# A change to a kernel

A Trainium2 kernel in raw Bass. Each change is traced through the code before it is run; then its result is given, and at the end why.

## The inputs

From the reference program:

~~~python
D_MODEL = 1024
BATCH = 1
SEQ = 1024
DEPTH = 1
HEAD_DIM = D_MODEL // 16
ATTN_HEADS = 6
ATTN_WIDTH = ATTN_HEADS * HEAD_DIM
ATTN_PATTERNS = ((128, 1), (512, 4), (2048, 16))
HEADS_PER_PATTERN = ATTN_HEADS // len(ATTN_PATTERNS)
CONV_GROUPS = 4
CONV_WIDTH = CONV_GROUPS * HEAD_DIM
CONV_TAPS = 31
LRU_HEADS = 6
LRU_WIDTH = LRU_HEADS * HEAD_DIM
LRU_CONV_TAPS = 4
LRU_C = 8.0
MIX_WIDTH = ATTN_WIDTH + CONV_WIDTH + LRU_WIDTH
D_FF = 4 * D_MODEL
RMS_EPS = 1e-6
LN_EPS = 1e-5
Q0 = 0
K0 = Q0 + ATTN_WIDTH
V0 = K0 + ATTN_WIDTH
CA0 = V0 + ATTN_WIDTH
CG0 = CA0 + CONV_WIDTH
LG0 = CG0 + CONV_WIDTH
LX0 = LG0 + LRU_WIDTH
IN_COLS = LX0 + LRU_WIDTH
DEPTH_2 = 2
N_META = 16
POOL_WIDTH = D_MODEL // 2
POOL_WINDOWS = (2, 4, 8, 16)
POOL_GROUPS = len(POOL_WINDOWS)
POOL_GROUP_DIM = POOL_WIDTH // POOL_GROUPS
N_HEADS = 8
QK_NOPE_DIM = 64
QK_ROPE_DIM = 32
QK_HEAD_DIM = QK_NOPE_DIM + QK_ROPE_DIM
V_HEAD_DIM = 64
MLA_WIDTH = N_HEADS * V_HEAD_DIM
KV_LORA_RANK = 256
def setup_inputs(seed=0):
    out = dict(first_inputs(seed))
    for name, value in second_inputs(seed + 1).items():
        if name != "x":
            out[name + "_2"] = value
    return out
def setup_inputs(seed=0):
    import zlib
    import numpy as np
    out = dict(_drawn_inputs(seed))
    spreads = {}
    factors = {'norm1_g': 5.015,
     'conv_dw_b': 4.877,
     'conv_ln_g': 7.251,
     'conv_ln_b': 8.0,
     'lru_ba': 8.0,
     'lru_bx': 8.0,
     'norm2_g': 3.235,
     'final_g': 2.85,
     'meta_tokens_2': 4.621,
     'norm_gain_2': 8.0,
     'pool_scale_2': 8.0,
     'q_a_norm_gain_2': 8.0,
     'kv_a_norm_gain_2': 8.0,
     'w_q_b_2': 2.707,
     'q_norm_gain_2': 8.0,
     'k_norm_gain_2': 8.0}
    for name, (base, spread) in spreads.items():
        noise = np.random.default_rng([zlib.crc32(name.encode()), seed]).standard_normal(out[name].shape)
        drawn = base * np.exp(spread * noise) if base else spread * noise
        out[name] = __import__('jax').numpy.asarray(drawn.astype(out[name].dtype))
    for name, factor in factors.items():
        out[name] = (out[name] * factor).astype(out[name].dtype)
    return out
~~~

## The kernel

This version passes the check below. Parts that the changes do not touch are left out, as marked.

~~~python
from contextlib import ExitStack
import numpy as np
import concourse.bass as bass
from concourse import mybir
F32 = mybir.dt.float32
F32R = mybir.dt.float32r
I32 = mybir.dt.int32
ALU = mybir.AluOpType
ACT = mybir.ActivationFunctionType
AX = mybir.AxisListType.X
P = 128
DM = 1024
KC = DM // P
T1 = 1024
META = 16
T2 = T1 + META
TP = 1044
TB = -(-TP // P)
# ... lines 19 to 24 stand in the diff
ATTN_HEADS, HD = 6, 64
PATTERNS = ((128, 1), (512, 4), (2048, 16))
CONV_TAPS, LRU_TAPS = 31, 4
DFF = 4096
FG = 4
GROUPS = DFF // P // FG
MH, NOPE, ROPE, VD = 8, 64, 32, 64
# ... lines 32 to 34 left out
UW = 1024
PARAM_COLS = {}
def _columns():
    at = 0
# ... lines 39 to 43 left out
        PARAM_COLS[name] = at
        at += n
    return at
NPARAM = _columns()
# ... lines 48 to 76 left out
    def step(self, k=1):
        self.n += k
    def value(self, back=0):
        n = self.n - back
        return n if self.reg is None else self.reg * self.per + n
    def wait(self, eng, back=0):
        if self.reg is None and self.n - back <= 0:
            return
        eng.wait_ge(self.sem, self.value(back))
class Loop:
    def __init__(self, reg, times, counts):
        self.times, self.counts = times, counts
        for c, per in counts:
            c.reg, c.per, c.start = reg, per, c.n
    def end(self):
        for c, per in self.counts:
            assert c.n - c.start == per, (c.sem, c.n - c.start, per)
            c.reg, c.n = None, c.start + per * self.times
UNITS_Z = 19
Z_BEFORE = 10
# ... lines 97 to 100 left out
def build(nc, xT, metaT, pos, params, consts, bands, lru_w, wstream, outT):
    with ExitStack() as ctx:
        def sem(name):
            return ctx.enter_context(nc.semaphore(name))
        start = -(-nc.sbuf_base // 64) * 64
        at = [start]
        def place(name, cols, dt=F32, offset=None):
# ... lines 108 to 113 left out
        X_, _ = place("residual", KC * TP)
# ... lines 115 to 119 left out
        C_, _ = place("shape_consts", NCONST)
        V_, _ = place("params", NPARAM)
        S_, _ = place("small", 64)
# ... lines 123 to 127 left out
        X, Ah, Al = chunks(X_, KC, TP), chunks(Ah_, KC, TP), chunks(Al_, KC, TP)
        Wraw, Wh, Wl = chunks(Wraw_, 2, UW), chunks(Wh_, 2, UW), chunks(Wl_, 2, UW)
        R, F, G = chunks(R_, NR, RW), chunks(F_, 8, RW), chunks(G_, 8, RW)
        ident, ones = C_[:, 0:128], C_[:, 128:256]
        ones96 = C_[:, 256:384]
        def param(name, i=0, rows=slice(0, P)):
            c = PARAM_COLS[name] + i
            return V_[rows, c:c + 1]
        PRING = 6
        QP = 3 * P
# ... lines 138 to 170 left out
        ENDS = [max(n for n in range(NB) if BLOCKS[n][0] == pc) for pc in range(NQP)]
# ... lines 172 to 201 left out
        acc = ctx.enter_context(nc.psum_tensor("acc", [P, 2, 3, 512], F32))
        aux = ctx.enter_context(nc.psum_tensor("aux", [P, 2, 512], F32))
        acc_q, acc_n = acc[:, 0, 0, :], acc[:, 0, 2, :]
        acc_s, acc_r = (acc[:, 1, 0, :], acc[:, 1, 1, :]), (acc[:, 0, 1, :], acc[:, 1, 2, :])
        spill_x = nc.dram_tensor("spill_x", (P, KC * TP), F32, kind="Internal").ap()
        spill_m = nc.dram_tensor("spill_m", (P, KC * TP), F32, kind="Internal").ap()
        spill_t = nc.dram_tensor("spill_t", (P, TP), F32, kind="Internal").ap()
        spill_g = nc.dram_tensor("spill_g", (P, KC * TP), F32, kind="Internal").ap()
        sems = {}
        for name in tuple(f"x_in{j}" for j in range(KC)) + tuple(f"reload{j}" for j in range(KC)) + (
# ... lines 212 to 225 left out
            "rough_ready", "rough_max", "max_ready", "max_turned", "max_row",
# ... lines 227 to 238 stand in the diff
                ("norm", 1, 0, 3), ("norm", 1, 3, 8), ("norm", 2, 0, 8)),
# ... lines 240 to 243 left out
        def acc_view(s, pieces, rows=slice(0, P)):
# ... lines 245 to 281 left out
                    pool.wait_ge(sems["unit_done"], n - 1)
# ... lines 283 to 289 left out
                        pool.wait_ge(sems["unit_done"], i * 2 + (s - 1))
# ... lines 291 to 313 left out
        def _(pe):
# ... lines 315 to 320 left out
            def take(s):
                free[s].wait(pe)
                free[s].step()
            def take_aux(s):
                aux_free[s].wait(pe)
                aux_free[s].step()
# ... lines 327 to 354 left out
            def wide_two(pieces, arrive, ws):
                for s in range(2):
                    unit.step()
                    unit_hi.step()
                    take(s)
                for k in range(KC):
                    pe.wait_ge(arrive[0], arrive[1] + k + 1)
                    for s in range(2):
                        if k == 0:
                            pe.wait_ge(unit.sem, unit.value(1 - s))
                        ins = chunk_products(s, ws[s], 0, k, k, P, Ah, Al, pieces, k == 0, k == KC - 1)
                        if k == KC - 1:
                            ins.then_inc(sems["unit_done"], 1)
# ... lines 368 to 383 left out
                        ins.then_inc(sems["unit_done"], 1)
            def wide_last(ks, ws):
                for s, i in led_pair():
# ... lines 387 to 391 left out
                    if i == KC - 1:
                        ins.then_inc(sems["unit_done"], 1)
                    elif s == 1:
                        ins.then_inc(sems["a_used"], 1)
            def next_unit():
                unit.step()
                unit_hi.step()
                pe.wait_ge(unit_hi.sem, unit_hi.value())
            def await_low():
                pe.wait_ge(unit.sem, unit.value())
# ... lines 402 to 462 stand in the diff
                pe.wait_ge(sems["sum_ready"], c["sum_ready"].value())
                n, w = pieces
                for p in range(n):
                    ins = nc.tensor.matmul(acc[:, s, p, 0:w], ones, squares[:, p * w:p * w + w],
                                           start=True, stop=True)
                ins.then_inc(ready[s], 1)
# ... lines 469 to 471 left out
            wide_two(PIECES1, (sems["a_ready"], a0), (0, 1))
            with pe.Fori(0, Z_BEFORE // 2 - 1) as i:
                loop = Loop(i, Z_BEFORE // 2 - 1, [(unit, 2), (unit_hi, 2), (free[0], 1), (free[1], 1)])
# ... lines 475 to 518 left out
            for g in range(3):
# ... lines 520 to 526 left out
                for j in range(2):
                    for b in range(2):
                        scores(g, j, b)
                    for b in range(2):
# ... lines 531 to 554 left out
                        ins.then_inc(ready[b], 1)
                        c["to_pe"].step()
                        pe.wait_ge(sems["to_pe"], c["to_pe"].value())
                        take_aux(0)
                        nc.tensor.matmul(aux[64 * j:64 * j + 64, 0, :], ones[:, 0:64], DG[:, 0:512],
                                         start=True, stop=True).then_inc(aux_ready[0], 1)
# ... lines 561 to 572 stand in the diff
                        if j == 0 and s == 0:
                            c["f_ready"].step(FG)
# ... lines 575 to 587 stand in the diff
                u = [ws0]
# ... lines 589 to 602 stand in the diff
                    c["f_ready"].step()
                    pe.wait_ge(sems["f_ready"], c["f_ready"].value())
                    matrix(j % 2, w, j * 128, [j], P, G, G[:, 4:8, :], PIECES2, None,
                           None if j < 3 else sems["unit_done"])
# ... lines 607 to 616 left out
                               None if s == 0 else sems["unit_done"])
# ... lines 618 to 639 left out
                            pe.wait_ge(sems["a_ready"], a_count + j + 1)
# ... lines 641 to 654 left out
                            pe.wait_ge(sems["a_ready"], a_count + j + 3)
# ... lines 656 to 819 left out
                for j in range(4):
                    next_unit()
                    w = ws()
                    for s in range(2):
                        if j == 0 and s == 0:
                            c["f_ready"].step(4)
                        matrix(s, w, s * 512, range(4), P, Fy[0], Fy[1], PIECES2,
                               c["f_ready"] if j == 0 and s == 0 else None,
                               None if s == 0 else sems["unit_done"])
                wide_led(PIECES2, (sems["a_ready"], a_count), (ws(), ws()))
                for j in range(2, KC - 2):
                    wide(j % 2, ws(), PIECES2)
                if l == LAYERS - 1:
# ... lines 833 to 839 stand in the diff
        def _(act):
            c = counts()
            free = (c["free0"], c["free1"])
            ready = (c["ready0"], c["ready1"])
            aux_free = (c["aux_free0"], c["aux_free1"])
            aux_ready = (c["aux_ready0"], c["aux_ready1"])
            unit = c["unit_done"]
            def do(ins, name="act_step"):
                ins.then_inc(sems[name], 1)
                c[name].step()
            def after(name="act_step"):
                c[name].wait(act)
            def await_unit(s):
                unit.step()
                act.wait_ge(unit.sem, unit.value())
            def await_ready(s):
                ready[s].step()
                act.wait_ge(ready[s].sem, ready[s].value())
            def release(ins, s):
                do(ins, f"free{s}")
            def copy(out, in_, scale=1.0):
                return nc.scalar.activation(out, in_, ACT.Copy, scale=scale)
# ... lines 862 to 869 left out
            def norm_scale(width, pieces, s, rs, dim, n):
                await_ready(s)
                release(nc.scalar.activation(cut(rs, pieces), acc_view(s, pieces), ACT.Ln,
                                             scale=1.0 / dim, bias=eps_col(1e-6, P)), s)
                after(f"free{s}")
                do(nc.scalar.activation(rs[:, 0:width], rs[:, 0:width], ACT.Exp, scale=-0.5), "rs_ready")
            def norm_stats(src, n, width, pieces, s, slots, rs, dim, eps, arrive):
                for j in range(n):
# ... lines 878 to 893 stand in the diff
                                c["piece_free"].step()
# ... lines 895 to 916 stand in the diff
            for j in range(KC):
                act.dma_start(X[:, j, META:T2], xT[P * j:P * j + P, :]).then_inc(sems[f"x_in{j}"], 16)
# ... lines 919 to 921 left out
            act.wait_ge(sems["to_act"], c["to_act"].value())
# ... lines 923 to 930 left out
            def recurrent_gates(j):
                if j:
                    c["to_act"].step()
                    act.wait_ge(sems["to_act"], c["to_act"].value())
                await_ready(0)
                release(nc.scalar.activation(cut(X[:, 0, :], PIECES1), acc_view(0, PIECES1), ACT.Sigmoid,
                                             bias=param("lbx", j)), 0)
# ... lines 938 to 943 left out
                act.wait_ge(sems["to_act"], c["to_act"].value())
# ... lines 945 to 948 left out
                act.wait_ge(sems["to_act"], c["to_act"].value())
# ... lines 950 to 997 left out
                act.wait_ge(sems["to_act"], c["to_act"].value())
                do(nc.scalar.activation(R[:, 2 + j, 0:T1], X[:, 2 + j, 0:T1], ACT.Sigmoid), "to_dve")
            log_and_exp()
            act.wait_ge(sems["a_ready"], 8 + 3)
# ... lines 1002 to 1015 left out
                        act.wait_ge(sems["to_act"], c["to_act"].value())
# ... lines 1017 to 1047 left out
            act.wait_ge(sems["to_act"], c["to_act"].value())
# ... lines 1049 to 1053 left out
            act.wait_ge(sems["to_act"], c["to_act"].value())
# ... lines 1055 to 1062 left out
            for j in range(KC - 2):
                updated(j % 2)
                square(X[:, j, META:T2], j, [t[:, 0:T1] for t in SQ])
                if j == 4:
                    c["to_act"].step()
                    act.wait_ge(sems["to_act"], c["to_act"].value())
                    do(nc.scalar.activation(R[:, 16, 0:TP], R[:, 16, 0:TP], ACT.Sin))
                    after()
                    rot = slice(ROPE, 2 * ROPE)
                    do(nc.scalar.activation(R[rot, 16, 0:TP], R[rot, 17, 0:TP], ACT.Sin,
                                            scale=param("sign", 0, rot)))
# ... lines 1074 to 1123 stand in the diff
                                            ACT.Sigmoid), "to_dve")
# ... lines 1125 to 1291 left out
                for j in range(4):
                    unit.step()
# ... lines 1294 to 1300 stand in the diff
                if last:
                    for j in range(KC):
                        updated(j % 2)
                        act.dma_start(outT[P * j:P * j + P, :], X[:, j, META:T2]).then_inc(sems["stored"], 16)
                    act.wait_ge(sems["stored"], 16 * KC)
        @block.vector
        def _(dve):
            c = counts()
            free = (c["free0"], c["free1"])
            ready = (c["ready0"], c["ready1"])
            aux_free = (c["aux_free0"], c["aux_free1"])
# ... lines 1312 to 1314 left out
            def do(ins, name="dve_step"):
                ins.then_inc(sems[name], 1)
                c[name].step()
                c[name].wait(dve)
            def await_unit():
                unit.step()
                dve.wait_ge(unit.sem, unit.value())
            def await_ready(s):
                ready[s].step()
                dve.wait_ge(ready[s].sem, ready[s].value())
            def await_free(s):
                free[s].step()
                free[s].wait(dve)
            def from_act():
                c["to_dve"].step()
                dve.wait_ge(sems["to_dve"], c["to_dve"].value())
# ... lines 1331 to 1371 stand in the diff
            def add_square(j, n, slots, cols, last="sum_ready"):
                c["sq_ready"].step()
                if j == 0:
                    return
                dve.wait_ge(sems["sq_ready"], c["sq_ready"].value())
                total = slots[0][:, cols]
                do(vec.tensor_tensor(total, total, slots[1 + j % 2][:, cols], ALU.add),
                   last if j == n - 1 else "sq_free" if j <= n - 3 else "dve_step")
            def normalise(n, src, gain, rs, y, width):
                c["rs_ready"].step()
                dve.wait_ge(sems["rs_ready"], c["rs_ready"].value())
                for j in range(n):
                    do(vec.scalar_tensor_tensor(y[:, 0:width], src(j), param(gain, j), rs[:, 0:width],
                                                ALU.mult, ALU.mult))
# ... lines 1386 to 1391 stand in the diff
            from_act()
            do(vec.tensor_tensor(S_[:, 9:12], S_[:, 9:12], S_[:, 6:9], ALU.add))
            do(vec.tensor_scalar_mul(S_[:, 9:12], S_[:, 9:12], 8.0))
# ... lines 1395 to 1438 left out
                do(vec.tensor_scalar(X[:, 1, full], X[:, 7, full], S_[:, 9 + j:10 + j], None, ALU.mult), "to_act")
# ... lines 1440 to 1476 left out
            dve.wait_ge(sems["rs_ready"], c["rs_ready"].value())
# ... lines 1478 to 1558 left out
            do(vec.tensor_tensor(top, top, R[:, 5, full], ALU.add), "to_act")
# ... lines 1560 to 1564 left out
            def add_to_residual(j, s, pieces, c0, width):
                x = X[:, j, c0:c0 + width].rearrange("p (a b) -> p a b", a=pieces[0])
                do(vec.tensor_tensor(x, acc_view(s, pieces), x, ALU.add), f"free{s}")
# ... lines 1568 to 1588 left out
                do(vec.tensor_scalar(cs, ang, pi, -pi, ALU.min, ALU.max), "to_act")
            dve.wait_ge(sems["xre_in"], 16)
            for j in range(KC - 2):
                await_unit()
# ... lines 1593 to 1599 left out
# ... lines 1600 to 1614 stand in the diff
                    else:
# ... lines 1616 to 1646 stand in the diff
                    u = R[:, g, :]
                    bufs = (X_[:, 4 * TP:4 * TP + 1060], X_[:, 6 * TP:6 * TP + 1060])
                    cur, first = u, 0
# ... lines 1650 to 1694 left out
                dve.wait_ge(sems["t_in"], 16 * (l + 1))
# ... lines 1696 to 1715 left out
                    dve.wait_ge(sems["rs_ready"], c["rs_ready"].value())
# ... lines 1717 to 1735 left out
                do(vec.tensor_copy(S_[:, 40:41], S_[:, 60:61]), "to_act")
# ... lines 1737 to 1848 left out
                do(vec.tensor_copy(S_[:, 40:41], S_[:, 60:61]), "to_act")
                for j in range(2, 4):
                    split(X[:, j, :], Fy[0][:, j, wide], Fy[1][:, j, wide], "f_ready")
                do(vec.tensor_copy(S_[:, 40:41], S_[:, 60:61]), "to_act")
# ... lines 1853 to 1862 left out
                    do(vec.tensor_tensor(y, y, X[:, j, :], ALU.add), "to_act")
# ... lines 1864 to 1882 left out
        at = 0
# ... lines 1884 to 1894 left out
    cols = [cg, cg + P, ca, ca + P] + [lx + P * j for j in range(3)] + [lg + P * j for j in range(3)]
# ... lines 1896 to 1902 left out
    up, down = rows(w["w_up"][0]), rows(w["w_down"][0])
# ... lines 1904 to 2009 left out
~~~

## The check

Each version is built for the chip and then run in the instruction-level simulator with its race detector on. The run must end, and the outputs must be finite and agree with the reference within bounds. A version can fail by a data race, a semaphore race, a deadlock, NaN or inf, wrong values, a read of memory that it has not written, or a refusal by the build. The simulator fills memory that was never written with NaN and refuses most reads of bytes that still belong to an earlier tile. The race detector takes semaphore waits and drains, with what follows from them, as order. Queue order serves between TensorE's matmuls and transposes, except in the row-tile case below; on another engine it does not order a compute instruction's write after an earlier compute instruction's read, whatever the distance. It also counts as data races, when nothing orders them, two engines on one PSUM bank and 32-partition quadrant, reads included; two matmuls from different row tiles of one tiling mode into one bank and quadrant; and two Pool instructions in which different Q7 cores both read or both write the same 16 partitions, the cores being counted from each operand's start partition. A wait on an engine's compute instruction covers its earlier compute instructions. Most reads of SBUF or PSUM bytes last written under another tensor's name are refused, padding included.

## Change 1, to the kernel above

~~~diff
--- before.py
+++ after.py
@@ -19,6 +19,13 @@
 LAYERS = 2
 PIECES1 = (2, 512)
 PIECES2 = (3, 348)
+CUTS1 = (META, META + 512, T2)
+CUTS2 = (0, 348, 696, TP)
+CUTS_MID = (META, 348, 696, T2)
+def own_columns(p, cuts):
+    off = META if cuts == CUTS1 else 0
+    return cuts[p] - off, cuts[p + 1] - off
+EPS = 1e-6
 RW = 1060
 NR = 19
 NEG = -1e30
@@ -227,12 +234,16 @@
             "s_ready", "p_in",
             "piece_done", "piece_free", "piece_squared", "piece_total", "piece_summed", "piece_scale",
             "piece_y", "piece_hi", "piece_lo",
+            "gain_squared", "gain_root", "meta_squared", "meta_summed", "meta_scale", "weighed", "plain",
+            "weighed_free", "plain_free", "x1_squared", "x1_total", "x1_summed", "x1_scale", "x1_done",
             "pv_done", "pv_ready0", "pv_ready1", "inv_ready", "inv_used", "av_free0", "av_free1",
         ):
             sems[name] = sem(name)
         block = ctx.enter_context(nc.Block())
         SQ = (R[:, 8, :], R[:, 9, :], R[:, 12, :])
         SQL = ((R[:, 6, :], R[:, 3, :], R[:, 2, :]), (R[:, 7, :], R[:, 1, :], R[:, 0, :]))
+        SPILL_ORDER = (2, 4, 5, 6, 7, 0, 1, 3)
+        SPILLED = (16 * KC, 16 * KC + 16)
         NORM_ORDER = {
             2: (("add", 0), ("norm", 0, 0, 4), ("add", 1), ("norm", 0, 4, 6), ("norm", 0, 6, 8), ("norm", 1, 0, 8)),
             3: (("add", 0), ("norm", 0, 0, 3), ("add", 1), ("norm", 0, 3, 5), ("norm", 0, 5, 8), ("add", 2),
@@ -402,61 +413,106 @@
             def wide(s, ws, pieces, arrive=None, ks=range(KC), m=P):
                 next_unit()
                 matrix(s, ws, 0, ks, m, Ah, Al, pieces, arrive, sems["unit_done"])
-            def sum_piece(p, w):
+            def sum_piece(p, cuts):
+                a, b = own_columns(p, cuts)
                 c["piece_total"].step()
                 pe.wait_ge(sems["piece_total"], c["piece_total"].value())
                 if p >= 2:
                     pe.wait_ge(sems["piece_scale"], c["piece_total"].value() - 2)
-                nc.tensor.matmul(aux[:, p % 2, 0:w], ones, R[:, 8, p * w:p * w + w], start=True,
+                nc.tensor.matmul(aux[:, p % 2, 0:b - a], ones, R[:, 8, a:b], start=True,
                                  stop=True).then_inc(sems["piece_summed"], 1)
-            def piece_products(s, ws, p, w, k, first, end):
-                for t, (wt, x) in enumerate(((Wh, Ah), (Wh, Al), (Wl, Ah))):
+            def piece_products(s, ws, p, w, k, first, end, parts=(0, 1, 2)):
+                pairs = ((Wh, Ah), (Wh, Al), (Wl, Ah))
+                for t in parts:
+                    wt, x = pairs[t]
                     ins = nc.tensor.matmul(acc[:, s, p, 0:w], wt[:, ws, k * P:k * P + P],
                                            x[:, k, p * w:p * w + w], start=(first and t == 0), stop=(end and t == 2))
                 return ins
-            def close_two(ws, pieces):
+            def close_two(ws, pieces, cuts):
                 n, w = pieces
                 for p in range(n):
                     for s in range(2):
                         if p == 0:
                             next_unit()
+                            take(s)
+                            for k in range(KC):
+                                piece_products(s, ws[s], p, w, k, k == 0, False, (0, 1))
                             await_low()
+                            for k in range(KC):
+                                ins = piece_products(s, ws[s], p, w, k, False, k == KC - 1, (2,))
+                            ins.then_inc(sems["piece_done"], 1)
+                        else:
+                            for k in range(KC):
+                                ins = piece_products(s, ws[s], p, w, k, k == 0, k == KC - 1)
+                                if k == KC - 1:
+                                    ins.then_inc(sems["piece_done" if p < n - 1 else "unit_done"], 1)
+                                if s == 0 and k == 4:
+                                    sum_piece(p - 1, cuts)
+            def close_down(ws, cuts):
+                n = len(cuts) - 1
+                next_unit()
+                await_low()
+                pairs = ((Wh, F), (Wh, F[:, 4:8, :]), (Wl, F))
+                for p in range(n):
+                    a, b = cuts[p] - META, cuts[p + 1] - META
+                    for s in range(2):
+                        if p == 0:
                             take(s)
-                        for k in range(KC):
-                            ins = piece_products(s, ws[s], p, w, k, k == 0, k == KC - 1)
-                            if k == KC - 1:
-                                ins.then_inc(sems["piece_done" if p < n - 1 else "unit_done"], 1)
-                            if p and s == 0 and k == 4:
-                                sum_piece(p - 1, w)
-            def open_two(ws, pieces):
+                        for k in range(FG):
+                            for t, (wt, x) in enumerate(pairs):
+                                ins = nc.tensor.matmul(acc[:, s, p, 0:b - a],
+                                                       wt[:, ws, s * 512 + k * P:s * 512 + k * P + P], x[:, k, a:b],
+                                                       start=(k == 0 and t == 0), stop=(k == FG - 1 and t == 2))
+                            if k == FG - 1:
+                                if p < n - 1:
+                                    ins.then_inc(sems["piece_done"], 1)
+                                else:
+                                    ins.then_inc(ready[0] if s == 0 else sems["unit_done"], 1)
+                            if p and s == 1 and k == 1:
+                                sum_piece(p - 1, cuts)
+            def open_two(ws, pieces, cuts):
                 n, w = pieces
                 lo0 = c["piece_lo"].n
                 free0 = c["piece_free"].n
                 c["piece_lo"].step(n * KC)
                 c["piece_free"].step(2 * (n - 1))
-                for p in range(n):
-                    ahead = 4 if p == 0 else 0
-                    at = 0
-                    for j in range(KC + ahead):
-                        for s, k in ((0, j), (1, j - ahead)):
-                            if not 0 <= k < KC:
-                                continue
+                ahead = 4
+                def begin(p, s):
+                    if p < n - 1:
+                        pe.wait_ge(sems["piece_free"], free0 + 2 * p + s + 1)
+                    else:
+                        take(s)
+                def arrived(p, k):
+                    pe.wait_ge(sems["piece_lo"], lo0 + KC * p + k + 1)
+                next_unit()
+                begin(0, 0)
+                for k in range(ahead):
+                    arrived(0, k)
+                    piece_products(0, ws[0], 0, w, k, k == 0, False, (0, 1))
+                await_low()
+                for k in range(ahead):
+                    piece_products(0, ws[0], 0, w, k, False, False, (2,))
+                sum_piece(n - 1, cuts)
+                next_unit()
+                begin(0, 1)
+                for k in range(KC):
+                    if k + ahead < KC:
+                        arrived(0, k + ahead)
+                        piece_products(0, ws[0], 0, w, k + ahead, False, k + ahead == KC - 1)
+                    piece_products(1, ws[1], 0, w, k, k == 0, False, (0, 1))
+                await_low()
+                for k in range(KC):
+                    piece_products(1, ws[1], 0, w, k, False, k == KC - 1, (2,))
+                for p in range(1, n):
+                    for k in range(KC):
+                        for s in range(2):
                             if k == 0:
-                                if p == 0:
-                                    next_unit()
-                                    await_low()
-                                if p < n - 1:
-                                    pe.wait_ge(sems["piece_free"], free0 + 2 * p + s + 1)
-                                else:
-                                    take(s)
+                                begin(p, s)
                             if s == 0:
-                                pe.wait_ge(sems["piece_lo"], lo0 + KC * p + k + 1)
+                                arrived(p, k)
                             ins = piece_products(s, ws[s], p, w, k, k == 0, k == KC - 1)
                             if p == n - 1 and k == KC - 1:
                                 ins.then_inc(sems["unit_done"], 1)
-                            at += 1
-                            if p == 0 and at == 8:
-                                sum_piece(n - 1, w)
             def norm_sum(s, pieces, squares):
                 take(s)
                 c["sum_ready"].step()
@@ -561,12 +617,19 @@
             wide_two(PIECES1, (sems["a_ready"], 8), (1, 0))
             for j in range(2, KC - 2):
                 wide(j % 2, (j + 1) % 2, PIECES1)
-            close_two((1, 0), PIECES1)
-            open_two((1, 0), PIECES1)
-            def expand_group(first):
+            close_two((1, 0), PIECES1, CUTS1)
+            open_two((1, 0), PIECES1, CUTS1)
+            def expand_group(first=False, last=False):
                 for j in range(2 if first else 0, FG):
                     wide(j % 2, (j + 1) % 2, PIECES1)
-                for j in range(4):
+                if last:
+                    pe.wait_ge(sems["meta_squared"], 1)
+                    take_aux(1)
+                    for t in range(KC):
+                        ins = nc.tensor.matmul(aux[:, 1, 0:META], ones, R[:, 17, META * t:META * t + META],
+                                               start=(t == 0), stop=(t == KC - 1))
+                    ins.then_inc(sems["meta_summed"], 1)
+                for j in range(3 if last else 4):
                     next_unit()
                     ws = (j + 1) % 2
                     for s in range(2):
@@ -575,13 +638,15 @@
                         matrix(s, ws, s * 512, range(4), P, F, F[:, 4:8, :], PIECES1,
                                c["f_ready"] if j == 0 and s == 0 else None,
                                None if s == 0 else sems["unit_done"])
-            expand_group(True)
-            with pe.Fori(0, GROUPS - 1) as i:
-                loop = Loop(i, GROUPS - 1, [(unit, FG + 4), (unit_hi, FG + 4), (free[0], FG // 2 + 4),
+            expand_group(first=True)
+            with pe.Fori(0, GROUPS - 2) as i:
+                loop = Loop(i, GROUPS - 2, [(unit, FG + 4), (unit_hi, FG + 4), (free[0], FG // 2 + 4),
                                             (free[1], FG // 2 + 4), (c["f_ready"], FG)])
-                expand_group(False)
+                expand_group()
                 loop.end()
-            norm_sum(0, PIECES1, R[:, 8, :])
+            expand_group(last=True)
+            aux_free[1].wait(pe)
+            close_down(0, CUTS_MID)
             a_count = 16
             ws0 = N_UNITS1 % 2
             for l in range(LAYERS):
@@ -589,14 +654,17 @@
                 def ws():
                     u[0] ^= 1
                     return u[0] ^ 1
-                if l == 0:
-                    norm_sum(0, PIECES2, R[:, 8, :])
-                    wide_two(PIECES2, (sems["a_ready"], a_count), (ws(), ws()))
-                    a_count += 8
-                else:
-                    open_two((ws(), ws()), PIECES2)
+                open_two((ws(), ws()), PIECES2, CUTS_MID if l == 0 else CUTS2)
                 for j in range(2, 8):
                     wide(j % 2, ws(), PIECES2)
+                    if l == 0 and j == 2:
+                        pe.wait_ge(sems["x1_total"], 1)
+                        pe.wait_ge(sems["piece_scale"], c["piece_total"].value())
+                        for p in range(2):
+                            take_aux(p)
+                            ins = nc.tensor.matmul(aux[:, p, :], ones, R[:, 16, CUTS1[p]:CUTS1[p + 1]],
+                                                   start=True, stop=True)
+                        ins.then_inc(sems["x1_summed"], 1)
                 next_unit()
                 w = ws()
                 for j in range(4):
@@ -833,7 +901,7 @@
                     for j in range(KC - 2, KC):
                         wide(j % 2, ws(), PIECES2)
                 else:
-                    close_two((ws(), ws()), PIECES2)
+                    close_two((ws(), ws()), PIECES2, CUTS2)
                 a_count += 8
                 ws0 = u[0]
         @block.scalar
@@ -878,16 +946,20 @@
                     arrive(j)
                     square(src(j), j, [t[:, 0:width] for t in slots])
                 norm_scale(width, pieces, s, rs, dim, n)
-            def norm_pieces(x0, pieces):
-                n, w = pieces
+            def norm_pieces(cuts, root=None):
+                n = len(cuts) - 1
+                if root is None:
+                    unit.step(2)
+                else:
+                    unit.step()
+                    ready[0].step()
                 for s in range(2):
-                    unit.step()
                     free[s].step()
                 sq = (R[:, 9, :], R[:, 12, :])
                 y = (R[:, 11, :], R[:, 18, :])
                 for at, step in enumerate(NORM_ORDER[n]):
                     p = step[1]
-                    cols = slice(p * w, p * w + w)
+                    cols, own = slice(cuts[p], cuts[p + 1]), slice(*own_columns(p, cuts))
                     if step[0] == "add":
                         for s in range(2):
                             if p < n - 1:
@@ -895,22 +967,24 @@
                                 c["piece_free"].wait(act)
                             else:
                                 free[s].wait(act)
-                            do(nc.scalar.activation(sq[s][:, cols], X[:, KC - 2 + s, x0 + p * w:x0 + p * w + w],
-                                                    ACT.Square), "piece_squared")
+                            do(nc.scalar.activation(sq[s][:, own], X[:, KC - 2 + s, cols], ACT.Square,
+                                                    scale=1.0 if root is None else root(KC - 2 + s)),
+                               "piece_squared")
                     else:
                         for j in range(step[2], step[3]):
                             c["piece_y"].step()
                             act.wait_ge(sems["piece_y"], c["piece_y"].value())
-                            do(copy(Ah[:, j, cols], y[j % 2][:, cols]), "piece_hi")
+                            do(copy(Ah[:, j, own], y[j % 2][:, own]), "piece_hi")
                     if at in NORM_SCALE_AFTER[n]:
                         p = NORM_SCALE_AFTER[n].index(at)
-                        cols = slice(p * w, p * w + w)
+                        own = slice(*own_columns(p, cuts))
                         c["piece_summed"].step()
                         act.wait_ge(sems["piece_summed"], c["piece_summed"].value())
-                        do(nc.scalar.activation(R[:, 10, cols], aux[:, p % 2, 0:w], ACT.Ln, scale=1.0 / DM,
-                                                bias=eps_col(1e-6, P)))
+                        do(nc.scalar.activation(R[:, 10, own], aux[:, p % 2, 0:cuts[p + 1] - cuts[p]], ACT.Ln,
+                                                scale=1.0 / DM,
+                                                bias=eps_col(EPS, P) if root is None else S_[:, 59:60]))
                         after()
-                        do(nc.scalar.activation(R[:, 10, cols], R[:, 10, cols], ACT.Exp, scale=-0.5), "piece_scale")
+                        do(nc.scalar.activation(R[:, 10, own], R[:, 10, own], ACT.Exp, scale=-0.5), "piece_scale")
             def eps_col(eps, rows):
                 col = 60 if eps == 1e-6 else 61
                 return S_[0:rows, col:col + 1]
@@ -1074,50 +1148,93 @@
                     after()
                     act.dma_start(spill_t, R[:, 16, 0:TP]).then_inc(sems["t_spilled"], 16)
                     log_and_exp()
-            norm_pieces(META, PIECES1)
+            norm_pieces(CUTS1)
             act.dma_start(X[:, :, 0:META], metaT.rearrange("(c p) t -> p c t", p=P)).then_inc(sems["meta_in"], 16)
-            with act.Fori(0, GROUPS) as i:
-                loop = Loop(i, GROUPS, [(unit, FG + 4), (free[0], FG // 2 + 4), (free[1], FG // 2 + 4),
-                                        (ready[0], 4)])
+            def rectify():
                 for j in range(FG):
                     s = j % 2
                     await_unit(s)
                     release(nc.scalar.activation(cut(R[:, 12 + j, :], PIECES1), acc_view(s, PIECES1),
                                                  ACT.Relu), s)
+            with act.Fori(0, GROUPS - 1) as i:
+                loop = Loop(i, GROUPS - 1, [(unit, FG + 4), (free[0], FG // 2 + 4), (free[1], FG // 2 + 4),
+                                            (ready[0], 4)])
+                rectify()
                 unit.step(4)
                 ready[0].step(4)
                 free[0].step(4)
                 free[1].step(4)
                 loop.end()
-            def both_free():
-                for s in range(2):
-                    free[s].wait(act)
+            act.wait_ge(sems["meta_in"], 16)
+            act.wait_ge(sems["gain_squared"], 1)
             log_and_exp()
-            both_free()
-            norm_stats(lambda j: X[:, j, META:T2], KC, T1, PIECES1, 0, SQ, R[:, 10, :],
-                       DM, 1e-6, lambda j: None)
+            do(nc.scalar.activation(S_[:, 0:8], S_[:, 0:8], ACT.Ln, bias=eps_col(EPS, P)))
+            after()
+            do(nc.scalar.activation(S_[:, 0:8], S_[:, 0:8], ACT.Exp, scale=0.5), "gain_root")
+            do(nc.scalar.activation(R[:, 17, 0:KC * META].rearrange("p (c t) -> p c t", c=KC), X[:, :, 0:META],
+                                    ACT.Square), "meta_squared")
+            rectify()
+            act.wait_ge(sems["meta_summed"], 1)
+            do(nc.scalar.activation(R[:, 17, 128:128 + META], aux[:, 1, 0:META], ACT.Ln, scale=1.0 / DM,
+                                    bias=eps_col(EPS, P)), "aux_free1")
+            c["aux_free1"].wait(act)
+            do(nc.scalar.activation(R[:, 17, 128:128 + META], R[:, 17, 128:128 + META], ACT.Exp, scale=-0.5),
+               "meta_scale")
+            def gain_root(j):
+                return S_[:, j:j + 1]
+            mid = slice(META, T2)
+            act.wait_ge(sems["gain_root"], 1)
+            for j in range(KC - 2):
+                s = j % 2
+                if s:
+                    unit.step()
+                else:
+                    ready[0].step()
+                free[s].step()
+                free[s].wait(act)
+                if j > 2:
+                    act.wait_ge(sems["weighed_free"], j - 2)
+                do(nc.scalar.activation((R[:, 8, mid], R[:, 9, mid], R[:, 12, mid])[0 if j == 0 else 1 + j % 2],
+                                        X[:, j, mid], ACT.Square, scale=gain_root(j)), "weighed")
+                if j > 2:
+                    act.wait_ge(sems["plain_free"], j - 2)
+                do(nc.scalar.activation((R[:, 16, mid], R[:, 13, mid], R[:, 14, mid])[0 if j == 0 else 1 + j % 2],
+                                        X[:, j, mid], ACT.Square), "plain")
             def by_signal(j):
                 c["to_act"].step()
                 act.wait_ge(sems["to_act"], c["to_act"].value())
             for l in range(LAYERS):
                 last = l == LAYERS - 1
                 if l == 0:
-                    act.wait_ge(sems["meta_in"], 16)
-                    norm_stats(lambda j: X[:, j, :], KC, TP, PIECES2, 0, SQ, R[:, 10, :],
-                               DM, 1e-6, by_signal)
+                    norm_pieces(CUTS_MID, gain_root)
+                    for s in range(2):
+                        do(nc.scalar.activation(R[:, 13 + s, mid], X[:, KC - 2 + s, mid], ACT.Square), "x1_squared")
                 else:
                     for j in range(KC - 2):
                         updated(j % 2)
                         square(X[:, j, :], j, [t[:, 0:TP] for t in SQ])
-                    norm_pieces(0, PIECES2)
-                act.dma_start(spill_x, X_[:]).then_inc(sems["spilled"], 16)
+                    norm_pieces(CUTS2)
+                    act.dma_start(spill_x, X_[:]).then_inc(sems["spilled"], 16)
                 act.wait_ge(sems["t_spilled"], 16)
-                act.dma_start(R[:, 17, 0:TP], spill_t).then_inc(sems["t_in"], 16)
+                def residual_scale():
+                    act.wait_ge(sems["x1_summed"], 1)
+                    for p in range(2):
+                        do(nc.scalar.activation(R[:, 13, CUTS1[p]:CUTS1[p + 1]], aux[:, p, :], ACT.Ln,
+                                                scale=1.0 / DM, bias=eps_col(EPS, P)), f"aux_free{p}")
+                    c["aux_free1"].wait(act)
+                    do(nc.scalar.activation(R[:, 13, mid], R[:, 13, mid], ACT.Exp, scale=-0.5), "x1_scale")
                 for j in range(4):
                     await_unit(j % 2)
                     if j == 0:
                         by_signal(0)
                     release(copy(cut(R[:, j, 16:], PIECES2), acc_view(j % 2, PIECES2)), j % 2)
+                    if l == 0 and j == 1:
+                        residual_scale()
+                if l == 0:
+                    for i, j in enumerate(SPILL_ORDER):
+                        act.wait_ge(sems["x1_done"], i + 1)
+                        act.dma_start(spill_x[:, TP * j:TP * j + TP], X[:, j, :]).then_inc(sems["spilled"], 16)
+                act.dma_start(R[:, 17, 0:TP], spill_t).then_inc(sems["t_in"], 16)
                 for j in range(4):
                     await_unit(j % 2)
                     do(nc.scalar.activation(cut(R[:, 4 + j, :], PIECES2), acc_view(j % 2, PIECES2),
@@ -1294,7 +1411,7 @@
                     ready[0].step()
                     free[0].step()
                     free[1].step()
-                act.wait_ge(sems["spilled"], 16 * (l + 1))
+                act.wait_ge(sems["spilled"], SPILLED[l])
                 for j in range(KC):
                     by_signal(0)
                     reload(X[:, j, :], spill_x, j)
@@ -1331,41 +1448,42 @@
             def split(src, hi, lo, name):
                 do(vec.tensor_copy(hi, src))
                 do(vec.tensor_tensor(lo, src, hi.bitcast(F32), ALU.subtract), name)
-            def norm_pieces(x0, pieces, gain):
-                n, w = pieces
+            def norm_pieces(cuts, gain, down=False):
+                n = len(cuts) - 1
                 sq, total = (R[:, 9, :], R[:, 12, :]), R[:, 8, :]
                 y = (R[:, 11, :], R[:, 18, :])
-                scaled = [0]
                 for step in NORM_ORDER[n]:
                     p = step[1]
-                    cols = slice(p * w, p * w + w)
+                    cols, own = slice(cuts[p], cuts[p + 1]), slice(*own_columns(p, cuts))
                     if step[0] == "add":
                         for s in range(2):
-                            x = X[:, KC - 2 + s, x0 + p * w:x0 + p * w + w]
+                            x = X[:, KC - 2 + s, cols]
                             if p < n - 1:
                                 c["piece_done"].step()
                                 dve.wait_ge(sems["piece_done"], c["piece_done"].value())
+                            elif down and s == 0:
+                                await_ready(0)
                             else:
                                 await_unit()
-                            do(vec.tensor_tensor(x, acc[:, s, p, 0:w], x, ALU.add),
+                            do(vec.tensor_tensor(x, acc[:, s, p, 0:cuts[p + 1] - cuts[p]], x, ALU.add),
                                "piece_free" if p < n - 1 else f"free{s}")
                         for s in range(2):
                             c["piece_squared"].step()
                             dve.wait_ge(sems["piece_squared"], c["piece_squared"].value())
-                            do(vec.tensor_tensor(total[:, cols], total[:, cols], sq[s][:, cols], ALU.add),
+                            do(vec.tensor_tensor(total[:, own], total[:, own], sq[s][:, own], ALU.add),
                                "piece_total" if s else "dve_step")
                         continue
                     def low(j):
                         c["piece_hi"].step()
                         dve.wait_ge(sems["piece_hi"], c["piece_hi"].value())
-                        do(vec.tensor_tensor(Al[:, j, cols], y[j % 2][:, cols], Ah[:, j, cols].bitcast(F32),
+                        do(vec.tensor_tensor(Al[:, j, own], y[j % 2][:, own], Ah[:, j, own].bitcast(F32),
                                              ALU.subtract), "piece_lo")
                     if step[2] == 0:
                         c["piece_scale"].step()
                         dve.wait_ge(sems["piece_scale"], c["piece_scale"].value())
                     for j in range(step[2], step[3]):
-                        do(vec.scalar_tensor_tensor(y[j % 2][:, cols], X[:, j, x0 + p * w:x0 + p * w + w],
-                                                    param(gain, j), R[:, 10, cols], ALU.mult, ALU.mult), "piece_y")
+                        do(vec.scalar_tensor_tensor(y[j % 2][:, own], X[:, j, cols], gain(j), R[:, 10, own],
+                                                    ALU.mult, ALU.mult), "piece_y")
                         if j > step[2]:
                             low(j - 1)
                     low(step[3] - 1)
@@ -1386,6 +1504,7 @@
                     split(y[:, 0:width], Ah[:, j, 0:width], Al[:, j, 0:width], "a_ready")
             dve.wait_ge(sems["consts_in"], 32)
             do(vec.memset(S_[:, 0:62], 1e-6))
+            do(vec.memset(S_[:, 59:60], EPS * EPS))
             do(vec.memset(S_[:, 61:62], 1e-5), "to_act")
             do(vec.tensor_scalar(S_[:, 9:12], V_[:, PARAM_COLS["lam"]:PARAM_COLS["lam"] + 3], -1.0, 0.0,
                                  ALU.mult, ALU.max))
@@ -1600,15 +1719,18 @@
                 if j == 3:
                     sine_arguments()
             add_square(KC - 3, KC - 2, SQ, full, "dve_step")
-            norm_pieces(META, PIECES1, "norm2")
-            with dve.Fori(0, GROUPS) as i:
-                loop = Loop(i, GROUPS, [(unit, FG + 4), (free[0], FG // 2 + 4), (free[1], FG // 2 + 4),
-                                        (ready[0], 4), (c["f_ready"], FG), (c["dve_step"], 2 * FG)])
+            norm_pieces(CUTS1, lambda j: param("norm2", j))
+            do(vec.memset(X[:, :, T2:TP], 0.0))
+            def square_group():
                 for j in range(FG):
                     unit.step()
                     await_free(j % 2)
                     do(vec.tensor_tensor(R[:, 11, full], R[:, 12 + j, full], R[:, 12 + j, full], ALU.mult))
                     split(R[:, 11, full], F[:, j, full], F[:, 4 + j, full], "f_ready")
+            with dve.Fori(0, GROUPS - 1) as i:
+                loop = Loop(i, GROUPS - 1, [(unit, FG + 4), (free[0], FG // 2 + 4), (free[1], FG // 2 + 4),
+                                            (ready[0], 4), (c["f_ready"], FG), (c["dve_step"], 2 * FG)])
+                square_group()
                 for j in range(KC):
                     if j % 2:
                         await_unit()
@@ -1616,31 +1738,56 @@
                         await_ready(0)
                     add_to_residual(j, j % 2, PIECES1, META, T1)
                 loop.end()
-            ready[0].step()
-            free[0].step()
-            do(vec.memset(X[:, :, T2:TP], 0.0))
+            final, first = PARAM_COLS["final"], PARAM_COLS["n2_0"]
+            do(vec.tensor_tensor(S_[:, 8:16], V_[:, final:final + 8], V_[:, first:first + 8], ALU.mult))
+            do(vec.tensor_tensor(S_[:, 0:8], V_[:, final:final + 8], V_[:, final:final + 8], ALU.mult),
+               "gain_squared")
+            square_group()
+            dve.wait_ge(sems["meta_in"], 16)
+            dve.wait_ge(sems["meta_scale"], 1)
+            meta = R[:, 17, 256:256 + KC * META].rearrange("p (c t) -> p c t", c=KC)
+            do(vec.tensor_tensor(meta, X[:, :, 0:META], R[:, 17, 128:128 + META].unsqueeze(1).to_broadcast([P, KC, META]),
+                                 ALU.mult))
             for j in range(KC):
-                add_square(j, KC, SQ, full)
-            c["rs_ready"].step()
-            dve.wait_ge(sems["rs_ready"], c["rs_ready"].value())
-            for j in range(KC):
-                do(vec.scalar_tensor_tensor(X[:, j, META:T2], X[:, j, META:T2], param("final", j),
-                                            R[:, 10, full], ALU.mult, ALU.mult), "to_act")
-                if j:
-                    add_square(j - 1, KC, SQ, slice(0, TP))
-            add_square(KC - 1, KC, SQ, slice(0, TP))
+                do(vec.tensor_scalar(meta[:, j, :], meta[:, j, :], param("n2_0", j), None, ALU.mult))
+            do(vec.tensor_copy(Ah[:, :, 0:META], meta))
+            do(vec.tensor_tensor(Al[:, :, 0:META], meta, Ah[:, :, 0:META].bitcast(F32), ALU.subtract))
+            for t in (Ah, Al):
+                do(vec.tensor_copy(t[:, :, T2:TP], X[:, :, T2:TP]))
+            mid = slice(META, T2)
+            totals = ((R[:, 8, mid], R[:, 9, mid], R[:, 12, mid], "weighed"),
+                      (R[:, 16, mid], R[:, 13, mid], R[:, 14, mid], "plain"))
+            for j in range(KC - 2):
+                if j % 2:
+                    await_unit()
+                else:
+                    await_ready(0)
+                add_to_residual(j, j % 2, PIECES1, META, T1)
+                if j > 1:
+                    for slots in totals:
+                        dve.wait_ge(sems[slots[3]], j)
+                        do(vec.tensor_tensor(slots[0], slots[0], slots[1 + (j - 1) % 2], ALU.add), slots[3] + "_free")
+            for slots in totals:
+                dve.wait_ge(sems[slots[3]], KC - 2)
+                do(vec.tensor_tensor(slots[0], slots[0], slots[1 + (KC - 3) % 2], ALU.add), slots[3] + "_free")
             wide = slice(0, TP)
-            dve.wait_ge(sems["meta_in"], 16)
             for l in range(LAYERS):
                 last = l == LAYERS - 1
                 if l == 0:
-                    ready[0].step()
-                    free[0].step()
-                    normalise(KC, lambda j: X[:, j, :], f"n2_{l}", R[:, 10, :], R[:, 11, :], TP)
+                    norm_pieces(CUTS_MID, lambda j: S_[:, 8 + j:9 + j], down=True)
+                    do(vec.memset(R[:, 0:4, 0:16], 0.0), "to_act")
+                    for s in range(2):
+                        dve.wait_ge(sems["x1_squared"], s + 1)
+                        do(vec.tensor_tensor(R[:, 16, mid], R[:, 16, mid], R[:, 13 + s, mid], ALU.add),
+                           "x1_total" if s else "dve_step")
+                    dve.wait_ge(sems["x1_scale"], 1)
+                    for j in SPILL_ORDER:
+                        do(vec.scalar_tensor_tensor(X[:, j, mid], X[:, j, mid], param("final", j), R[:, 13, mid],
+                                                    ALU.mult, ALU.mult), "x1_done")
                 else:
-                    norm_pieces(0, PIECES2, f"n2_{l}")
-                do(vec.memset(R[:, 0:4, 0:16], 0.0), "to_act")
-                dve.wait_ge(sems["spilled"], 16 * (l + 1))
+                    norm_pieces(CUTS2, lambda j: param(f"n2_{l}", j))
+                    do(vec.memset(R[:, 0:4, 0:16], 0.0), "to_act")
+                dve.wait_ge(sems["spilled"], SPILLED[l])
                 for g in range(4):
                     unit.step()
                     await_free(g % 2)
~~~

### Trace

1. Hunks in order.
   - Constants: CUTS1 (16,528,1040), CUTS2 (0,348,696,1044), CUTS_MID (16,348,696,1040), `own_columns`, EPS.
   - New semaphores, SPILL_ORDER, SPILLED (128,144).
   - PE: `sum_piece` by cuts, `close_two`/`open_two` split so Wl products come later, new `close_down` on acc and aux, meta sum on aux bank 1, x1 sums on aux.
   - ACT: `norm_pieces(cuts, root)`, `rectify`, gain root in S_[:,0:8], meta in R[:,17], squares into R 8/9/12 ("weighed") and R 16/13/14 ("plain"), `residual_scale`, eight spill DMAs, a later t_in load.
   - DVE: the matching norm, S_[:,59], S_[:,0:16], early pad memset, meta rows of Ah/Al, totals, x1 scaling.

2. Does the fused norm give the right numbers? With r = (mean x²+eps)^-1/2, x1 = x·r·f. The second norm needs mean(x²f²)r²+eps = r²(mean(x²(f²+eps))+eps²). The root is built by `ACT.Ln, bias=eps_col(EPS, P)` then `Exp, scale=0.5`, which is sqrt(f²+eps), and the bias is `S_[:, 59:60]` = 1e-12. The gain is final·n2_0 in S_[:,8:16]. The algebra is exact.

3. Do the group counts agree? PE runs first, Fori of 6, last: 8 groups. ACT and DVE run 7 in the loop plus one. In the last group PE runs three down units (ready0 three times, unit_done three times), then `close_down` adds one of each. ACT steps ready0 at j = 0, 2, 4 and unit at 1, 3, 5, then one each through `root is not None`. DVE does `await_ready(0)` for j = 0, 2, 4 and again in the norm with `down and s == 0`. free0/free1 advance 3+1 on all three. Counts agree.

4. Can weighed/plain deadlock or overwrite? ACT j=0 writes R8 and R16, j=1 R12/R14, j=2 R9/R13, j=3 waits `weighed_free` ≥ 1. DVE at j=2 waits weighed ≥ 2 and adds slot 1+(1%2)=2, giving free 1. ACT j=5 waits ≥ 3, reached at DVE j=4. The tail waits 6 and adds slot 2 (j=5). No cycle, and each slot is freed before reuse.

5. Is R[:,12] still being read by `square_group` when ACT writes j=1 squares? ACT first does `free[s].wait(act)`, raised by DVE's residual add, which follows `square_group` with each step waited on. Ordered. R8's earlier PE reads are covered by the waits on piece_summed.

6. Meta rows. ACT writes R[:,17,0:128] after meta_in; PE waits meta_squared ≥ 1, writes aux bank 1, raises meta_summed; ACT reads, raises aux_free1; PE has `aux_free[1].wait(pe)` before `close_down`. DVE writes Ah[:, :, 0:META] after `square_group`, whose `await_free` follows all four wide units of that group, so PE no longer reads Ah. Pad columns 1040:1044 of Ah/Al are filled from the memset X. `open_two` reads columns 0:1044, all written.

7. PSUM in `close_down`: widths 332, 348, 344 each fit one 512-column bank, and acc[:, s, p] gives each group its own bank. sum_piece(2) sits in `open_two`, on aux bank 0; x1 sums wait `piece_scale` at the total count before writing either bank. Two groups never share a bank here. The pieces of both s raise piece_done in the order DVE consumes them.

8. `close_two`/`open_two`: the Wh products start, the wait for low weights follows, then Wl products close the group with stop. In `open_two` s=0 chunks 4 to 7 run all three parts after chunks 0 to 3; start is set only at k=0, so the bank's accumulate bits are cleared once. The Trainium skill's PSUM page says a matmul without that flag adds where the bit is set, so the sum is complete.

9. Spill of x: ACT issues eight DMAs after x1_done 1 to 8; the wait is for all 128, the full count of every one, so sharing the semaphore is safe. Layer 1 adds 16, giving 144. DVE waits the same value before reusing X.

10. R[:,16] as a new buffer: who used it last? In the j == 4 branch ACT computes the sine there and issues `act.dma_start(spill_t, R[:, 16, 0:TP]).then_inc(sems["t_spilled"], 16)`. That DMA reads columns 0:1044. The new code then writes, at j = 0, `R[:, 16, mid]` with `ACT.Square`, "plain", on ACT. Is t_spilled waited first? The only printed wait is `act.wait_ge(sems["t_spilled"], 16)` in `for l in range(LAYERS)`, after `norm_pieces(CUTS_MID, gain_root)`, well after the plain squares.

11. Can another wait carry the order? Between the DMA and the write ACT waits sq_free, piece_free, free, piece_y, piece_summed, act_step, unit_done, meta_in, gain_squared, meta_summed, aux_free1, gain_root. All but meta_in are raised by PE, DVE or ACT itself, and no printed line of PE or DVE waits on t_spilled. meta_in belongs to a later DMA issued by ACT. The Trainium skill's DMA page says completion is not FIFO per issuing engine and nothing orders DMAs across the 16 engines; the ordering an author has is the DMA's own semaphore. So meta_in ≥ 16 need not mean that the spill is complete. A caveat remains: if the detector lets a wait on the later DMA cover the earlier one on that queue, this closes.

12. Was this exposed before? The old squares used SQ = R 8, 9, 12; R16 was not rewritten in the replaced blocks, and the old t_spilled wait guarded the read of spill_t. The new use of R16 is therefore the first rewrite without that wait. The DVE adds into R16 follow it and share the gap.

13. R[:,17] likewise: the old user is the Sin reading R[rot,17], followed by `after()`, so the meta squares are ordered behind it. The later DMA into R17 follows x1_done 8, hence every DVE use of the meta area.

14. Weighing: the counts, algebra, banks and deadlock checks close. The open place is the SBUF write to R[:,16] against the outstanding DMA read, unordered by any printed wait on any schedule, though by elapsed time the DMA would long be over and values would be right. The forecast is a data race reported at the first plain square; the remaining doubt is the treatment of meta_in and unseen waits.

Verdict before the run: it fails with a data race (chance of passing: 33 in 100).

### Result

The version passed the check. It also gave the right result on a Trainium2 chip.

## Why change 1 passed

A near version deadlocked:

~~~text
DeadlockException: Deadlock detected!
simulate(): machine quiescent with 58 timeline(s) still parked — deadlock:
  core 0 I-139: parked on SemWait { wait: SyncWait { sync_type: semaphore, id: 125, ant_name: Some("unit_done"), wait_mode: sem_ge_reg, wait_value: None, wait_reg: Some("Pool_tmp_123") }, receive_overhead_ns: 35 }
  core 0 I-17087: parked on SemWait { wait: SyncWait { sync_type: semaphore, id: 145, ant_name: Some("to_act"), wait_mode: sem_ge_imm, wait_value: Some(27), wait_reg: None }, receive_overhead_ns: 8 }
[cut]
~~~

From that version to this one:

~~~diff
--- before.py
+++ after.py
@@ -1776,4 +1776,5 @@
                 if l == 0:
                     norm_pieces(CUTS_MID, lambda j: S_[:, 8 + j:9 + j], down=True)
+                    do(vec.memset(R[:, 0:4, 0:16], 0.0), "to_act")
                     for s in range(2):
                         dve.wait_ge(sems["x1_squared"], s + 1)
@@ -1786,5 +1787,5 @@
                 else:
                     norm_pieces(CUTS2, lambda j: param(f"n2_{l}", j))
-                do(vec.memset(R[:, 0:4, 0:16], 0.0), "to_act")
+                    do(vec.memset(R[:, 0:4, 0:16], 0.0), "to_act")
                 dve.wait_ge(sems["spilled"], SPILLED[l])
                 for g in range(4):
~~~

The riskiest place is the order of DVE's signals around x1 in layer 0. ACT stops at `if j == 0: by_signal(0)` before its first copy. That copy frees acc slot 0, which PE's `wide` for j == 2 takes, and only then does PE raise "x1_summed". ACT runs `residual_scale()` at j == 1 and raises "x1_scale"; DVE's `dve.wait_ge(sems["x1_scale"], 1)` needs it.

In this version `do(vec.memset(R[:, 0:4, 0:16], 0.0), "to_act")` stands before that wait, so the chain runs one way: memset, copy, x1 sums, scale, DVE.

The near version put the memset after the x1 block. DVE then waited for "x1_scale" before signalling, while ACT waited for that signal. The message shows a wait on "to_act" for 27, likely this `by_signal(0)`, and a wait on "unit_done", likely Pool's weight feed stalled behind. The rule is the code's own wait order.

The R[:, 16] reuse also holds. The spill and the meta load are both 128-partition DMAs from ACT, so each uses 16 engines. The Trainium skill's DMA page says that a completed later descriptor means earlier ones on its engine queue have finished reading; `act.wait_ge(sems["meta_in"], 16)` precedes the squares.

The trace in hindsight. Step 11 went wrong, and steps 12 and 14 built on it. It dismissed `act.wait_ge(sems["meta_in"], 16)` because completion is not FIFO per issuing engine. That warning concerns DMAs using different numbers of engines. Here `spill_t` and `metaT.rearrange("(c p) t -> p c t", p=P)` both have 128 as slowest dimension, so 16 engines each. The hazard was a later write over a DMA's read, the very side for which the DMA page gives a guarantee; the step left that guarantee out. Step 11's caveat named the way out but left it untested.

No step visited the signal order that the near version breaks. Step 4 tested only the weighed and plain slots for deadlock, and step 9 took the x1 DMAs alone. Reading `by_signal(0)` at j == 0, `residual_scale()` at j == 1 and DVE's wait on "x1_scale" after the memset would have shown both the risk and the line that closes it. The counts in steps 3, 4 and 7 hold.

To carry over. When a change puts a round trip between two engines beside an existing signal, check that the signal is sent before the sender waits on the answer. Before calling a rewrite of a DMA's source a race, check whether a waited later DMA on the same queue uses the same engines.
